# A change to a kernel

A Trainium2 kernel in Tile. Each change is traced through the code before it is run; then its result is given, and at the end why.

## The inputs

From the reference program:

~~~python
D_MODEL = 1024
BATCH = 1
SEQ = 256
DEPTH = 1
POOL_WINDOWS = (2, 4, 8, 16)
POOL_GROUPS = 4
POOL_GC = 64
POOL_W = POOL_GROUPS * POOL_GC
M_HEADS = 4
M_DH = 64
M_W = M_HEADS * M_DH
M_CONV = 4
M_CHUNK = 128
A_HEADS = 8
A_DH = 64
A_W = A_HEADS * A_DH
MOBA_BLOCK = 256
MOBA_TOPK = 3
Q_BLOCK = 128
MIX_W = POOL_W + M_W + A_W
OFF_MQK = POOL_W
OFF_MV = OFF_MQK + 2 * M_W
OFF_MO = OFF_MV + M_W
OFF_MI = OFF_MO + M_W
OFF_MF = OFF_MI + M_HEADS
OFF_A = OFF_MF + M_HEADS
IN_W = OFF_A + 3 * A_W
D_FF = 2816
FFN_CONV = 3
EPS = 1e-6
kernel_name = 'hybrid_pool_mlstm_moba_convffn'
_drawn_inputs = setup_inputs
def setup_inputs(seed: int = 0) -> dict:
    key = jax.random.key(seed)
    ks = jax.random.split(key, 18)
    nrm = jax.random.normal
    f32 = jnp.float32
    return {
        'x': nrm(ks[0], (BATCH, SEQ, D_MODEL), f32),
        'ln1_g': 1.0 + 0.02 * nrm(ks[1], (DEPTH, D_MODEL), f32),
        'w_in': nrm(ks[2], (DEPTH, D_MODEL, IN_W), f32) * D_MODEL ** -0.5,
        'pool_w': nrm(ks[3], (DEPTH, POOL_GROUPS, POOL_GC, POOL_GC), f32) * POOL_GC ** -0.5,
        'pool_scale': 1.0 + 0.1 * nrm(ks[4], (DEPTH, POOL_W), f32),
        'm_conv': nrm(ks[5], (DEPTH, M_CONV, 2 * M_W), f32) * M_CONV ** -0.5,
        'm_b_i': 0.1 * nrm(ks[6], (DEPTH, M_HEADS), f32),
        'm_b_f': jnp.linspace(3.0, 6.0, M_HEADS, dtype=f32)[None, :] + 0.01 * nrm(ks[7], (DEPTH, M_HEADS), f32),
        'm_norm_g': 1.0 + 0.02 * nrm(ks[8], (DEPTH, M_W), f32),
        'a_q_g': 1.0 + 0.02 * nrm(ks[9], (DEPTH, A_DH), f32),
        'a_k_g': 1.0 + 0.02 * nrm(ks[10], (DEPTH, A_DH), f32),
        'w_out': nrm(ks[11], (DEPTH, MIX_W, D_MODEL), f32) * MIX_W ** -0.5,
        'ln2_g': 1.0 + 0.02 * nrm(ks[12], (DEPTH, D_MODEL), f32),
        'w_up': nrm(ks[13], (DEPTH, D_MODEL, 2 * D_FF), f32) * D_MODEL ** -0.5,
        'ffn_conv': nrm(ks[14], (DEPTH, FFN_CONV, 2 * D_FF), f32) * FFN_CONV ** -0.5,
        'w_down': nrm(ks[15], (DEPTH, D_FF, D_MODEL), f32) * D_FF ** -0.5,
    }
def setup_inputs(seed=0):
    import zlib
    import numpy as np
    out = dict(_drawn_inputs(seed))
    spreads = {}
    factors = {'ln1_g': 3.854,
     'm_b_i': 195.212,
     'm_norm_g': 29.081,
     'a_q_g': 8.0,
     'a_k_g': 8.0,
     'ln2_g': 4.284}
    for name, (base, spread) in spreads.items():
        noise = np.random.default_rng([zlib.crc32(name.encode()), seed]).standard_normal(out[name].shape)
        drawn = base * np.exp(spread * noise) if base else spread * noise
        out[name] = __import__('jax').numpy.asarray(drawn.astype(out[name].dtype))
    for name, factor in factors.items():
        out[name] = (out[name] * factor).astype(out[name].dtype)
    return out
~~~

## The kernel

This version passes the check below. Parts that the changes do not touch are left out, as marked.

~~~python
from contextlib import ExitStack
import numpy as np
import concourse.bass as bass
import concourse.tile as tile
from concourse import mybir
from concourse._compat import with_exitstack
F32 = mybir.dt.float32
F32R = mybir.dt.float32r
BF16 = mybir.dt.bfloat16
AF = mybir.ActivationFunctionType
ALU = mybir.AluOpType
AX = mybir.AxisListType
P = 128
S = 256
D = 1024
KT = D // P
NT = S // P
# ... lines 18 to 21 left out
WIN = (2, 4, 8, 16)
# ... lines 23 to 35 left out
PLACE = {
# ... lines 37 to 41 left out
    7): 3.064854, ("sa", 1): 3.1, ("of", 0, 5): 3.25, ("of", 1, 5): 3.3, ("hi", 1, 0): 3.4, ("of", 0, 6): 3.45,
    ("lo", 1, 0): 3.5, ("hi", 1, 1): 3.55, ("lo", 1, 1): 3.6, ("of", 1, 6): 3.65, ("of", 0, 7): 3.7, ("of", 1,
    7): 3.75, ("sa", 2): 3.8, ("sa", 3): 3.85, ("hi", 1, 2): 3.9, ("lo", 1, 2): 3.92, ("h", 3): 3.934091, ("l",
    3): 3.95, ("hi", 1, 3): 4.667, "n1s": 5.06357, "sum": 5.16357, "setup": 5.29657, ("hi", 2, 0): 5.465431,
    "ld": 5.510634, ("lo", 1, 3): 5.56357, "n1g": 6.375886, "n1n": 6.376586, ("lo", 2, 0): 6.442435, ("hi", 2,
    1): 6.443135, ("of", 1): 6.502359, ("vi", 0): 6.667, ("lo", 2, 1): 6.702359, ("hi", 3, 0): 7.751561, ("vi",
    1): 7.8, ("lo", 3, 0): 9.2, ("of", 0): 9.4, "pg": 9.6, "ga": 9.8, "gain": 10.2, "gm": 10.4, "rbt":
    10.465689, "rb": 10.466389, "gs": 10.6, "bm": 10.8, ("hi", 3, 1): 11.2, ("lo", 3, 1): 11.4, ("hi", 4, 0):
    12.6, "br": 12.641628, ("hi", 5, 0): 12.657334, "gc": 12.8, ("hi", 4, 1): 12.891099, ("hi", 5, 1):
    12.891799, ("cz", "mq", 0): 13.25, ("lo", 4, 0): 13.5, ("cz", "mq", 1): 13.667496, "gco": 13.75, ("lo", 5,
    0): 14.5, ("cy", "mq", 0): 16.22563, ("hi", 6, 1): 16.431567, ("cy", "mq", 1): 16.681567, ("hi", 6, 0):
    16.900324, "gce": 17.336131, ("lo", 4, 1): 17.536131, ("ct", "mq", 0): 18.923608, ("lo", 6, 1): 19.123608,
    ("ct", "mq", 1): 19.333, ("lo", 5, 1): 19.356876, ("hi", 7, 0): 19.573608, ("cz", "mk", 0): 19.756439,
    ("hi", 7, 1): 19.974283, ("lo", 6, 0): 20.129047, ("cz", "mk", 1): 20.129747, ("cy", "mk", 0): 20.210096,
# ... lines 56 to 85 stand in the diff
    "B", 0): 42.929, ("ex", "B", 0): 43.2, ("pt", "A", 1, 1): 43.4, ("PT", "A", 1, 0): 43.6, ("av", "B", 1):
    44.066788, ("S", "B", 1): 44.121934, ("lo", 12, 0): 44.333, ("mx", "B", 1): 44.667, ("pt", "A", 1, 0): 45.5,
    ("av", "A", 1): 45.947298, ("O", "A", 0): 46.25, ("O", "A", 1): 46.375, ("hi", 14, 1): 46.625, ("lo", 14,
    1): 46.829552, ("lo", 12, 1): 46.875, ("ex", "B", 1): 48.333, ("dv", "B", 1): 48.667, ("oh", "A", 1):
    49.333, ("dv", "B", 0): 49.867136, ("ol", "A", 1): 50.077, ("da", "B", 1): 50.154, ("PT", "B", 1, 0):
    50.231, ("hi", 14, 0): 50.308, ("lo", 13, 1): 50.385, ("da", "B", 0): 50.462, ("PT", "B", 0, 0): 50.538,
    ("oh", "A", 0): 50.846, ("PT", "B", 0, 1): 50.905698, ("ol", "A", 0): 50.923, ("PT", "B", 1, 1): 50.982698,
    ("pt", "B", 0, 0): 51.1, ("lo", 14, 0): 51.169245, ("pt", "B", 1, 1): 51.2, ("pt", "B", 0, 1): 51.242237,
    ("pt", "B", 1, 0): 51.3, ("hi", 16, 0): 51.4, ("O", "B", 0): 51.6, ("lo", 16, 0): 51.7, ("hi", 15, 0):
    51.868274, ("O", "B", 1): 51.9, ("lo", 15, 0): 52.333, ("oh", "B", 0): 52.667, ("oh", "B", 1): 53.25, ("ol",
    "B", 1): 53.5, ("ol", "B", 0): 53.75, ("hi", 16, 1): 57.06196, ("hi", 15, 1): 58.81196, ("lo", 16, 1):
    59.06196, ("lo", 15, 1): 59.31196, "n2a": 61.227888, "n2t": 61.561888, "n2r": 62.144888, "n2f": 62.5, "n2e":
    62.75, "n2b": 63.05,
}
SPLITS = (4.6, 5.6, 7.6, 9.6, 10.6, 11.6, 12.6, 13.6, 14.6, 16.6)
IN_UNITS = ["of", "vi", "mq", "mk", "A0", "A1", "pool", "B0", "B1", "V0", "V1"]
PAIRS = {"A": ("akA", "aqA"), "B": ("akB", "aqB"), "V": ("avA", "avB")}
OUT_K = [0, 2, 4, 6]
N_IN = len(IN_UNITS)
N_OUT = len(OUT_K)
N_DOWN = D_FF // 256
U_OUT = N_IN
U_UP = U_OUT + N_OUT
# ... lines 109 to 115 stand in the diff
Q_MC = Q_G2 + KT
Q_PS = Q_MC + 16
Q_GQ = Q_PS + 2
Q_GK = Q_GQ + 1
Q_BI = Q_GK + 1
Q_BF = Q_BI + 1
Q_FC = Q_BF + 1
Q_END = Q_FC + 3 * 2 * NPAIR
@with_exitstack
def kernel_body(
    ctx: ExitStack,
    tc: tile.TileContext,
# ... lines 128 to 134 left out
):
    nc = tc.nc
    cpool = ctx.enter_context(tc.tile_pool(name="cpool", bufs=1))
    wpool = ctx.enter_context(tc.tile_pool(name="wpool", bufs=3))
    first_half = ExitStack()
    tpool = first_half.enter_context(tc.tile_pool(name="tpool", bufs=2))
    dpool = ctx.enter_context(tc.tile_pool(name="dpool", bufs=1, space=bass.MemoryType.DRAM))
    psum = ctx.enter_context(tc.tile_pool(name="psum", bufs=4, space=bass.MemoryType.PSUM))
    mix = ExitStack()
    psum_m = mix.enter_context(tc.tile_pool(name="psum_m", bufs=4, space=bass.MemoryType.PSUM))
    mpool = first_half.enter_context(tc.tile_pool(name="mpool", bufs=1))
    ctx.enter_context(tc.manual_schedule())
# ... lines 147 to 153 stand in the diff
        return psum.tile(shape, F32, tag="aux", name=name, bufs=4)
    hi_t, lo_t, raw_t, home = {}, {}, {}, {}
    more_raw = []
    def unit_cols(u):
        return UMAX if u < N_IN and IN_UNITS[u] in ("vi", "of") else 2048
    s_far, s_raw = {}, {}
    later = [(U_DOWN + i, x) for i in range(N_DOWN) for x in range(1 + (i in SEVEN))]
    def load(u, at=None):
        x = 0
        if u >= U_DOWN:
            if not later:
                return
            u, x = later.pop(0)
        n = 2048 if x else 3 * 512 if u - U_DOWN in SEVEN else unit_cols(u)
        raw = at
        if at is None:
            raw = wpool.tile([P, UMAX], F32, tag="raw", name=f"{('raw', 'sum')[x]}{u}", bufs=RAW_BUFS)
        home[u, x] = at
# ... lines 172 to 180 left out
    def split_hi(u, part, parts):
        if u not in hi_t:
            hi_t[u] = wpool.tile([P, SLOT], F32R, tag="hi", name=f"hi{u}", bufs=HL_BUFS)
        n = unit_cols(u)
        s = slice(part * n // parts, (part + 1) * n // parts)
        nc.scalar.activation(hi_t[u][:, s], raw_t[u][:, s], AF.Copy)
    def split_lo(u, part, parts):
        if u not in lo_t:
            lo_t[u] = wpool.tile([P, SLOT], F32R, tag="lo", name=f"lo{u}", bufs=HL_BUFS)
        n = unit_cols(u)
        s = slice(part * n // parts, (part + 1) * n // parts)
# ... lines 192 to 200 left out
    ones = mpool.tile([P, P], F32, name="ones")
    par = cpool.tile([P, Q_END], F32, name="par")
    con = mpool.tile([P, C_END], F32, name="con")
    nc.gpsimd.memset(ones, 1.0)
    nc.gpsimd.affine_select(ident, ones, [[-1, P]], ALU.is_equal, 0.0, base=0, channel_multiplier=1)
    head = [wpool.tile([P, UMAX], F32, tag="raw", name=f"head{q}", bufs=RAW_BUFS) for q in range(2)]
# ... lines 207 to 211 left out
        return blocks[k // 4][:, k % 4, S:]
    raw_t[1] = wpool.tile([P, UMAX], F32, tag="raw", name="raw1", bufs=RAW_BUFS)
    def first_load(p):
        a, b = PARTS[p]
        c = slice(KT * (a > 0) + HB * a, KT + HB * b)
        d = slice(KT * (0 < a < 4) + HB * (a % 4), KT * (a < 4) + HB * (a % 4 + b - a))
        nc.sync.dma_start(head[a // 4][:, d], xt[:, c])
    for p in range(len(PARTS)):
        first_load(p)
    for a in (0, 4):
        c = slice(a * UMAX // KT, (a + 4) * UMAX // KT)
        nc.sync.dma_start(raw_t[1][:, c], wg[:, c])
# ... lines 224 to 230 stand in the diff
    def table(name):
        nc.scalar.preload_act_table_set(name)
    def hi_lo(hi, lo, src):
        nc.scalar.activation(hi, src, AF.Copy)
        nc.vector.tensor_sub(lo, src, hi.bitcast(F32))
    def rsqrt(v, shape, tag):
        r = tpool.tile(shape, F32, tag=f"{tag}r0", name=f"{tag}r0")
        t = tpool.tile(shape, F32, tag=f"{tag}nt", name=f"{tag}nt")
        nc.scalar.activation(t, v, AF.Ln)
        nc.scalar.activation(r, t, AF.Exp, scale=-0.5)
        nc.vector.scalar_tensor_tensor(t, r, -0.5, r, op0=ALU.mult, op1=ALU.mult)
        nc.vector.tensor_mul(t, t, v)
# ... lines 243 to 247 left out
    def norm_square(t, c, parts, tag):
        if c == 0:
            sst[t] = tpool.tile([P, parts], F32, tag=f"ss{parts}", name=f"{tag}ss{t}")
# ... lines 251 to 253 left out
    def norm_sum(t, tag):
        ss = sst[t]
        v = tpool.tile([P, 1], F32, tag="ssv", name=f"{tag}v{t}")
# ... lines 257 to 260 left out
    def norm_apply(t, tag):
        r = rsqrt(sst[t], [P, 1], "row")
        xn = big(f"{tag}xn{t}")
        for c in range(2):
            s = slice(c * 512, c * 512 + 512)
# ... lines 266 to 272 left out
    def norm_transpose(t, tag):
        if t:
            up_t["r", t] = aux([P, 512], f"upr{t}")
        pts = [aux([P, 3, P], f"{tag}pt{t}_{b}") for b in range(3)]
# ... lines 277 to 279 left out
    def norm_evict(t, pts, g, ks=range(KT)):
        for k in [NORM_ORDER[i] for i in ks]:
            dh = h_hi[:, k, t * P:(t + 1) * P]
            dl = h_lo[:, k, t * P:(t + 1) * P]
            pt = pts[k // 3][:, k % 3, :]
            nc.scalar.activation(dh, pt, AF.Copy, scale=g[:, k:k + 1])
            nc.vector.scalar_tensor_tensor(dl, pt, g[:, k:k + 1], dh.bitcast(F32), op0=ALU.mult, op1=ALU.subtract)
# ... lines 287 to 296 left out
    def product_rows(u, dst, t, ks=range(KT)):
        hw, lw = operand(hi_t, u), operand(lo_t, u)
        ts_ = slice(t * P, (t + 1) * P)
        for two in zip(ks[::2], ks[1::2]):
            for k in two:
                nc.tensor.matmul(dst, h_hi[:, k, ts_], hw[:, k, :], start=k == 0, stop=False)
                nc.tensor.matmul(dst, h_lo[:, k, ts_], hw[:, k, :], start=False, stop=False)
            for k in two:
# ... lines 305 to 313 left out
    h_fb = wpool.tile([P, SLOT], F32, tag="hi", name="h_f", bufs=HL_BUFS)
    h_f = h_fb[:, :KT * S].rearrange("p (k c) -> p k c", c=S)
    sq1 = wpool.tile([P, SLOT], F32, tag="lo", name="sq1", bufs=HL_BUFS)[:, :KT * S]
    sqk = sq1.rearrange("p (k c) -> p k c", c=S)
    rb = mpool.tile([P, S], F32, name="rb")
# ... lines 319 to 321 left out
    def first_hi(q):
        ks = slice(*QUARTERS[q])
        nc.scalar.activation(h_hi[:, ks, :], h_f[:, ks, :], AF.Copy)
    def first_lo(q):
        ks = slice(*QUARTERS[q])
# ... lines 327 to 332 left out
    n1v = tpool.tile([P, NT], F32, tag="n1v", name="n1v")
    def first_square(q):
        ks = slice(*QUARTERS[q])
# ... lines 336 to 346 left out
    def first_factors():
        r = newton("n1")
        for t in range(NT):
            r_t[t] = r[:, t:t + 1]
            diag = mid(f"diag{t}", P)
# ... lines 352 to 358 left out
    def factors():
        nc.scalar.activation(rb, r_t["b"], AF.Copy)
    pieces = {}
    def put(key, f, *after, at=None):
        place = PLACE.get(key, at)
        if place is None:
            place = max(pieces[a][0] for a in after) + STEP
        for a in after:
            assert pieces[a][0] < place, (key, a)
        pieces[key] = (place, f, after)
    mix_hi = mpool.tile([P, KT, S], F32R, name="mix_hi")
    mix_lo = mpool.tile([P, KT, S], F32R, name="mix_lo")
    mask = mpool.tile([P, S], F32, name="mask")
    mb = mpool.tile([P, 3, 4, P], F32, name="mb")
    gg = mpool.tile([P, 1], F32, name="gg")
    v_aug = mpool.tile([P, NT, 4, 65], F32, name="v_aug")
    gates = mpool.tile([P, NT, 8], F32, name="gates")
    gm = mpool.tile([P, NT, 256], F32, name="gm")
    rows = mpool.tile([4, 2, S], F32, name="rows")
    cols = mpool.tile([P, NT, 8], F32, name="cols")
    av = mpool.tile([P, NT, 512], F32, name="av")
    ps_t, sb = {}, {}
# ... lines 381 to 388 left out
    def setup_gain():
        nc.vector.scalar_tensor_tensor(gg, pcol(Q_GQ), 0.125, pcol(Q_GK), op0=ALU.mult, op1=ALU.mult)
# ... lines 391 to 395 left out
    def bulk_pair(name, t, half):
# ... lines 397 to 402 left out
        dst, ts_ = ps_t[name[0], t], slice(t * P, (t + 1) * P)
# ... lines 404 to 418 left out
            nc.tensor.matmul(ps_t["of", t], h_f[:, k, t * P:(t + 1) * P], wk(k), start=k == 0, stop=k == KT - 1)
    def evict_of(t):
        ps = ps_t["of", t]
        nc.scalar.activation(gates[:, t, 4:8], ps[:, 256:260], AF.Copy, scale=r_t[t])
        nc.scalar.activation(gm[:, t, :], ps[:, :256], AF.Copy, scale=r_t[t])
    def evict_vi(t):
        ps = ps_t["vi", t]
        nc.scalar.activation(gates[:, t, 0:4], ps[:, 256:260], AF.Copy, scale=r_t[t])
        nc.scalar.activation(v_aug[:, t, :, :64], ps[:, :256].rearrange("p (h e) -> p h e", e=64), AF.Copy,
                             scale=r_t[t])
    def conv_z(name, j):
        z = tpool.tile([P, S], F32, tag="cz", name=f"{name}z{j}")
        nc.vector.tensor_mul(z, ps_t[name, j], rb)
        sb["z", name, j] = z
    def conv_y(name, j):
        y = mpool.tile([P, S], F32, name=f"{name}T{j}")
        nc.scalar.activation(y, sb["z", name, j], AF.Copy, scale=pcol(Q_MC + (0 if name == "mq" else 2) + j + 12))
        sb[name, j] = y
# ... lines 437 to 444 left out
    def sigmoids():
# ... lines 446 to 448 left out
        for key in QK:
            sb["sg", key] = mid("sg")
# ... lines 451 to 456 left out
    def guess(key, v, shape, tag):
        r = tpool.tile(shape, F32, tag=f"{tag}r0", name=f"{tag}r0")
        t = tpool.tile(shape, F32, tag=f"{tag}nt", name=f"{tag}nt")
        nc.scalar.activation(t, v, AF.Ln)
        nc.scalar.activation(r, t, AF.Exp, scale=-0.5)
# ... lines 462 to 468 left out
    def head_squares(name, t):
        sq = mid(f"{name}sq{t}")
        nc.scalar.activation(sq, ps_t[name, t], AF.Square, scale=r_t[t])
        sb["sq", name, t] = sq
    def head_sums(name, t):
        if t == 0:
            sb["ss", name] = tpool.tile([P, NT, 4], F32, tag=name[:2] + "ss", name=f"{name}ss")
# ... lines 476 to 482 left out
    def evict_q(name, t):
        q = mid(f"{name}{t}")
        nc.scalar.activation(q, ps_t[name, t], AF.Copy, scale=r_t[t])
# ... lines 486 to 493 left out
    def evict_k(g, t):
        k = mid(f"kn{g}{t}")
# ... lines 496 to 499 left out
    def qk_t(name):
        pt = aux([P, 2, S], f"{name}T")
        for j in range(2):
            for t in range(NT):
                nc.tensor.transpose(pt[:, j, t * P:(t + 1) * P], sb["row", name, t][:, j * P:(j + 1) * P], ident)
        ps_t["T", name] = pt
    def qk_out(name, j):
        y = mpool.tile([P, S], F32, name=f"{name}T{j}")
        nc.scalar.activation(y, ps_t["T", name][:, j, :], AF.Copy, scale=gg if name[1] == "k" else 1.0)
        sb[name, j] = y
    def evict_av(name, t):
        c = 256 * (name == "avB")
        nc.scalar.activation(av[:, t, c:c + 256], ps_t[name, t], AF.Copy, scale=r_t[t])
# ... lines 513 to 520 left out
    def gate_logs():
        fa = mid("fa")[:4, :]
        nc.scalar.activation(fa, ps_t["pg"][:, 1, :], AF.Abs, bias=b_f)
        nc.scalar.activation(fa, fa, AF.Exp, scale=-1.0)
        nc.scalar.activation(fa, fa, AF.Ln, bias=1.0)
        sb["fa"] = fa
    def gate_min():
        sb["mn"] = mid("mn")[:4, :]
        nc.vector.tensor_scalar(sb["mn"], ps_t["pg"][:, 1, :], b_f, 0.0, op0=ALU.add, op1=ALU.min)
    def gate_scans():
        mr = mid("mr", 384)[:4, :]
        nc.vector.tensor_tensor_scan(gc, sb["mn"], sb["fa"], 0.0, op0=ALU.add, op1=ALU.subtract)
        nc.vector.scalar_tensor_tensor(ar, ps_t["pg"][:, 0, :], b_i, gc, op0=ALU.add, op1=ALU.subtract)
        nc.vector.tensor_tensor_scan(mr[:, P:], ar, ar, 0.0, op0=ALU.max, op1=ALU.max)
        nc.vector.tensor_copy(mr[:, :P], mr[:, S:])
        nc.vector.tensor_add(gc, gc, mr[:, P:])
        sb["mr"] = mr
    def spread_max():
        sb["far"] = dpool.tile([3, 4, P], F32, name="far")
        nc.sync.dma_start(sb["far"].rearrange("b h c -> h b c"), sb["mr"].rearrange("h (b c) -> h b c", c=P))
# ... lines 541 to 551 left out
    def gate_cols_exp():
        nc.scalar.activation(cols[:, :, 4:8], ps_t["mcols"][:, :, 4:8], AF.Exp, scale=-1.0)
    def decay(h):
        e = mb[:, :, h, :]
        nc.scalar.activation(e[:, 1:], e[:, 1:], AF.Exp, bias=cols[:, 0, h:h + 1], scale=-1.0)
        nc.scalar.activation(e[:, 0], e[:, 0], AF.Exp, bias=cols[:, 1, h:h + 1], scale=-1.0)
        sb["wt", h] = e
    def mscore_t(j):
        for half in range(2):
            ps_t["mS", 2 * j + half] = aux([P, 3, P], f"mS{2 * j + half}")
        q, k = sb["mq", j], sb["mk", j]
        for s, o in ((0, slice(1, 3)), (1, 0)):
            for half in range(2):
                hs = slice(64 * half, 64 * half + 64)
                nc.tensor.matmul(ps_t["mS", 2 * j + half][:, o], k[hs, s * P:(s + 1) * P], q[hs, s * P:],
                                 start=True, stop=True)
    def mscore(h):
        e = sb["wt", h]
        nc.vector.scalar_tensor_tensor(e, ps_t["mS", h], 0.125, e, op0=ALU.mult, op1=ALU.mult)
    def mnum_t(t):
        pn = aux([P, 4, 65], f"num{t}")
        for h in range(4):
            e = sb["wt", h]
# ... lines 575 to 580 left out
    def mnum(t):
        pn = ps_t["num", t]
        num, den = pn[:, :, :64], pn[:, :, 64]
        rho = tpool.tile([P, 4], F32, tag="rho", name=f"rho{t}")
# ... lines 585 to 587 left out
        hm = mid(f"hm{t}").rearrange("p (h e) -> p h e", e=64)
        nc.vector.tensor_tensor(hm, num, rho.unsqueeze(2).to_broadcast([P, 4, 64]), op=ALU.mult)
        sb["hm", t] = hm
    def mnum_squares(t):
        sq = mid(f"hsq{t}").rearrange("p (h e) -> p h e", e=64)
        nc.scalar.activation(sq, sb["hm", t], AF.Square)
        sb["hsq", t] = sq
    def mnum_sums(t):
        v = tpool.tile([P, 4], F32, tag="hv", name=f"hv{t}")
# ... lines 597 to 599 left out
    def mnum_guess(t):
        guess(("hm", t), sb["hv", t], [P, 4], "hm")
    def mnorm(t):
        hm, r = sb["hm", t], newton(("hm", t))
        nc.vector.tensor_tensor(hm, hm, r.unsqueeze(2).to_broadcast([P, 4, 64]), op=ALU.mult)
        hf = hm.rearrange("p h e -> p (h e)")
        nc.vector.tensor_mul(hf, hf, gm[:, t, :])
        sb["hf", t] = hf
    def mout_t(t):
        pt = aux([P, 2, P], f"hmT{t}")
        for j in range(2):
            nc.tensor.transpose(pt[:, j, :], sb["hf", t][:, j * P:(j + 1) * P], ident)
        ps_t["hmT", t] = pt
    def out_hi(dst, key):
        nc.scalar.activation(mix_hi[dst], ps_t[key], AF.Copy)
    def out_lo(dst, key):
        nc.vector.tensor_sub(mix_lo[dst], ps_t[key], mix_hi[dst].bitcast(F32))
    spans = ((0, slice(0, P)), (1, slice(P, 384)))
    def score_t(g, j):
        q, k = sb["aq" + g, j], sb["ak" + g, j]
        pss = [aux([P, 384], f"S{g}{j}{half}") for half in range(2)]
        for o, t in ((slice(0, P), slice(0, P)), (slice(P, 384), slice(P, S))):
            for half in range(2):
                hs = slice(64 * half, 64 * half + 64)
                nc.tensor.matmul(pss[half][:, o], q[hs, t], k[hs, :t.stop], start=True, stop=True)
        ps_t["S", g, j] = pss
    def prob_max(g, j):
        pss, rq = ps_t["S", g, j], sb["rq", g]
        mx = tpool.tile([P, 2, NT], F32, tag="mx", name=f"mx{g}{j}")
        pr = big(f"pr{g}{j}")[:, :768].rearrange("p (h c) -> p h c", c=384)
        sb["pr", g, j] = pr
        for half in range(2):
            for t, s in spans:
                nc.vector.tensor_tensor_reduce(pr[:, half, s], pss[half][:, s], mask[:, P - P * t:], 1.0, 3 * NEG,
                                               op0=ALU.add, op1=ALU.max, accum_out=mx[:, half, t:t + 1])
        for half in range(2):
            nc.vector.scalar_tensor_tensor(mx[:, half, :], mx[:, half, :], -1.0, rq[:, :, 2 * j + half],
                                           op0=ALU.mult, op1=ALU.mult)
        sb["mx", g, j] = mx
    def prob_exp(g, j):
        pr, rq, mx = sb["pr", g, j], sb["rq", g], sb["mx", g, j]
        sm = tpool.tile([P, 2, NT], F32, tag="sm", name=f"sm{g}{j}")
        for half in range(2):
            for t, s in spans:
                nc.scalar.activation(pr[:, half, s], pr[:, half, s], AF.Exp, bias=mx[:, half, t:t + 1],
                                     scale=rq[:, t, 2 * j + half:2 * j + half + 1],
# ... lines 646 to 652 left out
    def prob_div_act(g, j):
        pr, sm = sb["pr", g, j]
        for t, s in spans:
            nc.scalar.activation(pr[:, 0, s], pr[:, 0, s], AF.Copy, scale=sm[:, 0, t:t + 1])
    def probs_t(g, j, half):
        pr = sb["pr", g, j][0]
        pt = aux([P, 384], f"PT{g}{j}{half}")
        for c in range(0, 384, P):
            nc.tensor.transpose(pt[:, c:c + P], pr[:, half, c:c + P], ident)
        ps_t["PT", g, j, half] = pt
    def probs_sb(g, j, half):
        p = mid(f"pts{g}{j}{half}", 384)
        if half:
            nc.vector.tensor_copy(p, ps_t["PT", g, j, half])
        else:
            nc.scalar.activation(p, ps_t["PT", g, j, half], AF.Copy)
        sb["PT", g, j, half] = p
    def attn_t(g, j):
        tix = 2 * (g == "B") + j
        po = aux([P, S], f"O{g}{j}")
        for s in range(2):
            for half in range(2):
                hd = slice((2 * tix + half) * 64, (2 * tix + half) * 64 + 64)
                o, pts = po[64 * half:64 * half + 64, :], sb["PT", g, j, half]
                if s == 0:
                    nc.tensor.matmul(o, av[:, 0, hd], pts[:, :S], start=True, stop=False)
                else:
# ... lines 680 to 701 stand in the diff
        nc.tensor.matmul(py, con[:, C_PW + j * P:C_PW + (j + 1) * P], sb["pld", j], start=True, stop=True)
        ps_t["ply", j] = py
    def pool_hi(j):
        nc.scalar.activation(mix_hi[:, j, :], ps_t["ply", j], AF.Copy, scale=pcol(Q_PS + j))
    def pool_lo(j):
        nc.vector.scalar_tensor_tensor(mix_lo[:, j, :], ps_t["ply", j], pcol(Q_PS + j),
                                       mix_hi[:, j, :].bitcast(F32), op0=ALU.mult, op1=ALU.subtract)
    acc = {}
    def rows_product(u, lhs, kk, first, last, t, cs=(0, 1), ks=(0, 1), sub=(0, 512)):
        hw = hi_t[u][:, :2048].rearrange("p (k c) -> p k c", c=D)
        lw = lo_t[u][:, :2048].rearrange("p (k c) -> p k c", c=D)
        tok = slice(t * P, (t + 1) * P)
# ... lines 714 to 725 left out
    def residual(t, c):
        s = slice(c * 512, c * 512 + 512)
        nc.vector.tensor_add(xs[:, t, s], acc[t, c], xs[:, t, s])
    def do(f, *a):
        return lambda: f(*a)
    NP = len(PARTS)
    for p in range(NP):
        put(("f", p), do(first_full, p), at=2 * p - 11)
        for t in range(NT):
            put(("of", t, p), do(of_rows, t, p), ("f", p), *([("of", t, p - 1)] if p else []),
                *([("of", 0, p)] if t else [("of", 1, p - 1)] if p else []), at=2 * p - 9.5 + 0.2 * t)
    for q in range(4):
        f = [("f", p) for p in range(*QUARTERS[q])]
        put(("h", q), do(first_hi, q), *f, at=2 * q - 8.5)
        put(("l", q), do(first_lo, q), ("h", q), at=2 * q - 8)
    for q in range(4):
        put(("hi", 1, q), do(split_hi, 1, q, 4), at=(-0.5, 0, 4.4, 4.5)[q])
        put(("lo", 1, q), do(split_lo, 1, q, 4), ("hi", 1, q), at=(0.5, 1, 4.45, 4.55)[q])
    for q in range(4):
        put(("sq", q), do(first_square, q), at=2 * q - 8.45)
    put("ld", next_loads, ("of", 1, NP - 1), *((n, q) for n in ("h", "l", "sq") for q in range(4)), at=0.5)
    for n in range(4):
        put(("sa", n), do(first_add, n),
            *((("sq", 2 * n), ("sq", 2 * n + 1)) if n < 2 else (("sa", 0), ("sa", 1)) if n == 2 else (("sa", 2),)),
            at=(-5.5, -1.2, -1, 3.94)[n])
    put("n1s", first_sums_t, ("sa", 3), at=4.55)
    put("sum", first_mean, "n1s", at=4.65)
    n = 4
    done, part = {}, {}
    for name in IN_UNITS[1:]:
        two = name[0] in PAIRS
        f = bulk_pair if two else bulk_rows if name == "vi" else bulk_cols
        order = [(0, 0), (0, 1), (1, 0), (1, 1)]
        for j, half in sorted(order, key=lambda o: o[::-1]) if two or name == "vi" else order:
            put(("b", n), do(f, name, j, half), at=n)
            for m in PAIRS[name[0]] if two else (name,):
# ... lines 762 to 765 left out
    for i, t in OUT_ORDER:
        for k in range(2):
            put(("b", n), do(w_out, i, t, k), at=n)
            done["wo", i, t] = ("b", n)
            n += 1
    for c in range(2):
        for i in (2, 3):
            for k in range(2):
                put(("b", n), do(w_out, i, 1, k, (c,)), at=n)
# ... lines 775 to 777 left out
    for u in range(2, U_UP + 2):
        for q in range(2):
            at = SPLITS[h] if h < len(SPLITS) else SPLITS[-1] + 2 * (h - len(SPLITS) + 1)
            put(("hi", u, q), do(split_hi, u, q, 2), at=at)
            put(("lo", u, q), do(split_lo, u, q, 2), ("hi", u, q), at=at + 1)
            h += 1
    put("n1g", lambda: guess("n1", n1v, [P, NT], "n1"), "sum", at=4.7)
    put("n1n", do(first_factors), "n1g", at=4.8)
# ... lines 786 to 788 left out
        put(("of", t), do(evict_of, t), "n1n", ("of", t, NP - 1))
        put(("vi", t), do(evict_vi, t), "n1n", done["vi", t])
    put("setup", setup, at=8.2)
    put("gain", setup_gain, at=8.2)
    put("pg", gates_t, ("of", 0), ("of", 1), ("vi", 0), ("vi", 1))
    put("ga", gate_logs, "pg")
    put("gm", gate_min, "pg")
    put("gs", gate_scans, "ga", "gm")
    put("bm", spread_max, "gs")
    put("br", spread_back, "bm", "setup")
    put("gc", gate_cols_t, "gs")
    put("gco", gate_cols, "gc")
# ... lines 801 to 807 stand in the diff
        for j in range(2):
            put(("cz", name, j), do(conv_z, name, j), "rb", done[name, j])
            put(("cy", name, j), do(conv_y, name, j), ("cz", name, j))
            put(("ct", name, j), do(conv_taps, name, j), ("cy", name, j))
    put("sig", sigmoids, ("of", 0), ("of", 1), *(("ct", *k) for k in QK))
    for k in QK:
        put(("si", k), do(silu, k), "sig")
    for t in range(NT):
        put(("gg", t), do(gate_gain, t), "sig")
    for h in range(4):
        put(("wt", h), do(decay, h), "br", "gco")
    for j in range(2):
        put(("mS", j), do(mscore_t, j), ("si", ("mq", j)), ("si", ("mk", j)))
        for h in (2 * j, 2 * j + 1):
            put(("me", h), do(mscore, h), ("mS", j), ("wt", h))
    for t in range(NT):
        put(("mN", t), do(mnum_t, t), *(("me", h) for h in range(4)), ("vi", 0), ("vi", 1), "setup")
        put(("md", t), do(mnum, t), ("mN", t), "gce")
        put(("mq2", t), do(mnum_squares, t), ("md", t))
        put(("mr", t), do(mnum_sums, t), ("mq2", t))
        put(("ml", t), do(mnum_guess, t), ("mr", t))
        put(("mn", t), do(mnorm, t), ("ml", t), ("gg", t))
        put(("mT", t), do(mout_t, t), ("mn", t))
        dst = (slice(None), slice(2, 4), slice(t * P, (t + 1) * P))
        put(("mh", t), do(out_hi, dst, ("hmT", t)), ("mT", t))
        put(("mlo", t), do(out_lo, dst, ("hmT", t)), ("mh", t))
    for g in "AB":
        for name in ("ak" + g, "aq" + g):
            for t in range(NT):
                put(("hq", name, t), do(head_squares, name, t), "n1n", done[name, t])
                put(("hs", name, t), do(head_sums, name, t), ("hq", name, t))
                if name[1] == "q":
                    put(("qe", name, t), do(evict_q, name, t), "n1n", done[name, t])
            put(("hm", name), do(head_mean, name), ("hs", name, 0), ("hs", name, 1))
            put(("hg", name), do(head_guess, name), ("hm", name))
        put(("kn", g), do(k_norm, g), ("hg", "ak" + g))
        for t in range(NT):
            put(("ke", g, t), do(evict_k, g, t), ("kn", g))
        put(("qn", g), do(q_norm, g), ("hg", "aq" + g))
        put(("kT", g), do(qk_t, "ak" + g), ("ke", g, 0), ("ke", g, 1))
        put(("qT", g), do(qk_t, "aq" + g), ("qe", "aq" + g, 0), ("qe", "aq" + g, 1))
        for j in range(2):
            put(("ko", g, j), do(qk_out, "ak" + g, j), ("kT", g), "gain")
            put(("qo", g, j), do(qk_out, "aq" + g, j), ("qT", g))
        for j in range(2):
            put(("S", g, j), do(score_t, g, j), ("ko", g, j), ("qo", g, j), "setup")
            put(("mx", g, j), do(prob_max, g, j), ("S", g, j), ("qn", g))
            put(("ex", g, j), do(prob_exp, g, j), ("mx", g, j))
            put(("dv", g, j), do(prob_div, g, j), ("ex", g, j))
            put(("da", g, j), do(prob_div_act, g, j), ("dv", g, j))
            for half in range(2):
                put(("PT", g, j, half), do(probs_t, g, j, half), ("dv", g, j) if half else ("da", g, j))
                put(("pt", g, j, half), do(probs_sb, g, j, half), ("PT", g, j, half))
# ... lines 861 to 863 left out
    for g in "AB":
        for j in range(2):
            tix = 2 * (g == "B") + j
            dst = (slice(None), 4 + tix, slice(None))
            put(("O", g, j), do(attn_t, g, j), ("pt", g, j, 0), ("pt", g, j, 1), ("av", g, 0), ("av", g, 1))
# ... lines 869 to 878 left out
    made = ((("pll", 0), ("pll", 1)), (("mlo", 0), ("mlo", 1)), (("ol", "A", 0), ("ol", "A", 1)),
            (("ol", "B", 0), ("ol", "B", 1)))
    for n in range(4, n_end):
        if n < 8:
            half = part[n][1]
            need(("b", n), *(("lo", 1, q) for q in range(2 * half, 2 * half + 2)),
                 *(("l", q) for q in range(2 * half + 2)))
        elif n < 44:
            need(("b", n), ("lo", *part[n]))
        elif n < 56:
            i, t = OUT_ORDER[(n - 44) // 2]
            need(("b", n), ("lo", U_OUT + i, n % 2), *(made[i][t:t + 1] if i == 1 else made[i]))
# ... lines 891 to 896 left out
    put("n2a", lambda: [norm2_add(0, 0), norm2_add(0, 1), norm_scale(0, "n2")], done["wo", 3, 0],
        at=n_end - 4 + 0.5)
    put("n2t", do(norm2_transpose, 0), "n2a", at=n_end - 2 + 0.3)
    put("n2e", lambda: norm_evict(0, n2[0], g2), "n2t", at=n_end - 2 + 0.5)
    put("n2r", do(residual, 1, 0), ("b", n_end - 5), "n2a", at=n_end - 2 + 0.4)
    put("n2f", do(split_hi, U_UP + 2, 0, 4), ("hi", U_UP + 1, 1), at=n_end - 1 + 0.4)
    put("n2b", do(norm_square, 1, 0, 2, "n2"), "n2r", "n2e", at=n_end - 1 + 0.5)
# ... lines 904 to 906 left out
    def up_rows(t, ks):
        if t == 0 and ks[0] == 0:
            up_t["r", t] = mm([P, 512], f"upr{t}")
        ts_ = slice(t * P, (t + 1) * P)
# ... lines 911 to 917 left out
    def up_rows_out(t):
        up_r[t] = a_sv[:, 2 * t:2 * t + 2, :].rearrange("p j t -> p (j t)")
        nc.scalar.activation(up_r[t], up_t["r", t], AF.Copy)
# ... lines 921 to 940 left out
    fpool = ctx.enter_context(tc.tile_pool(name="fpool", bufs=1))
# ... lines 942 to 944 left out
    slot = {2 * i + k: 2 * n + k for n, i in enumerate(SEVEN) for k in range(2)}
    upool = ctx.enter_context(tc.tile_pool(name="upool", bufs=1))
    def pair(name):
        return upool.tile([P, 2 * S], F32, tag="pair", name=name, bufs=3)
    def one(name):
        return upool.tile([P, S], F32, tag="one", name=name, bufs=4)
    for n in range(MORE_RAW):
        more_raw.append(upool.tile([P, 2048], F32, name=f"more_raw{n}"))
# ... lines 953 to 963 left out
    psum_u = ctx.enter_context(tc.tile_pool(name="psum_u", bufs=2, space=bass.MemoryType.PSUM))
    def up(i, half):
        u = U_UP + i
        w = operand((hi_t, lo_t)[half], u)
        if half == 0:
            up_t[i] = psum_u.tile([P, 2, 2 * S], F32, tag="up", name=f"up{i}", bufs=2)
# ... lines 970 to 977 left out
    def up_sum(i):
        ps = up_t[i]
        zl = pair(f"zl{i}").rearrange("p (j t) -> p j t", t=S)
        nc.scalar.activation(zl, ps[:, :, S:], AF.Copy)
# ... lines 982 to 984 left out
    def up_last(i):
        for j in range(2):
            n = 10 + 2 * i + j
            y_t[i, j] = one(f"fy{i}{j}") if i > 1 else a_sv[:, n, :]
            nc.scalar.activation(y_t[i, j], up_t[i][j], AF.Copy, scale=pcol(Q_FC + i + NPAIR * j + 4 * NPAIR))
# ... lines 990 to 1002 left out
    def up_out_hi(i):
        n = P if i in slot and i % 2 == 0 else S
        nc.scalar.activation(a_hi[:, i, :n], y_t[i, 1][:, :n], AF.Copy)
# ... lines 1006 to 1010 left out
    def far_step(i, n):
        b = w[U_DOWN + i].rearrange("p (b c) -> p b c", c=512)
        at, src, block = ((slice(0, 1), b, 0), (slice(1, 3), b, 2), (slice(3, 4), b, 1), (slice(0, 2), b, 3),
                          (slice(2, 3), s_far[i], 0), (slice(3, 4), s_far[i], 2))[n]
        nc.gpsimd.dma_start(s_far[i][:, at, :], src[:, block:block + 1, :].to_broadcast([P, at.stop - at.start, 512]),
# ... lines 1016 to 1096 left out
    def down_seven(i):
        if i == SEVEN[0]:
            for a, b in ((1, 5), (6, 7)):
                m = psum_u.tile([P, 2, 2 * S], F32, tag="up", name=f"m{a}{b}", bufs=2)
# ... lines 1101 to 1108 left out
    def half_hl(h, l, src, s):
        nc.scalar.activation(h[:, s], src, AF.Copy)
        nc.vector.tensor_sub(l[:, s], src, h[:, s].bitcast(F32))
    def sums(i):
        u = U_DOWN + i
        raw, s = raw_t[u], s_raw[i]
        hi_t[u], p_hi[i] = (wpool.tile([P, SLOT], F32R, tag="hi", name=f"{n}{u}", bufs=HL_BUFS) for n in ("hi", "ph"))
        lo_t[u], p_lo[i] = (wpool.tile([P, SLOT], F32R, tag="lo", name=f"{n}{u}", bufs=HL_BUFS) for n in ("lo", "pl"))
# ... lines 1117 to 1119 left out
        halves = slice(0, 768), slice(768, 1536)
        if d:
            d[0]()
        nc.scalar.activation(hi_t[u][:, halves[0]], raw[:, halves[0]], AF.Copy)
        nc.vector.tensor_sub(lo_t[u][:, halves[0]], raw[:, halves[0]], hi_t[u][:, halves[0]].bitcast(F32))
        yield
        nc.scalar.activation(hi_t[u][:, halves[1]], raw[:, halves[1]], AF.Copy)
# ... lines 1127 to 1134 left out
        half_hl(p_hi[i], p_lo[i], s[:, :D], slice(0, D))
        hi_lo(*s_hl[i], a_sv[:, 2 * n:2 * n + 2, :].rearrange("p k t -> p (k t)"))
        half_hl(p_hi[i], p_lo[i], s[:, D:2048], slice(D, 2 * D))
        load_next(u, 1)
        yield
    def prepare(i):
        if i in SEVEN:
            for _ in sums(i):
# ... lines 1143 to 1146 left out
    def combine():
        x = [[xs[:, t, c * 512:c * 512 + 512] for c in range(2)] for t in range(NT)]
        m1, v = pair("m1"), pair("mv")
        nc.scalar.activation(m1, m_t[1], AF.Copy)
# ... lines 1151 to 1158 left out
    def finish(t, c, sub=(0, 512), queue=nc.sync):
        s = slice(c * 512 + sub[0], c * 512 + sub[1])
# ... lines 1161 to 1165 left out
    first = sums(SEVEN[0])
# ... lines 1167 to 1177 left out
    for i in range(N_DOWN):
        pairs.append(pairs[-1] + 1 + (i in SEVEN))
    ready = 3
    for i in range(LAST[0]):
        while ready < N_DOWN and pairs[ready + 1] - HL_BUFS <= pairs[i]:
# ... lines 1183 to 1200 left out
    for h, (sub, queue) in enumerate((((0, 256), nc.scalar), ((256, 512), nc.sync))):
        acc[1, 1] = psum_u.tile([P, 2, 2 * S], F32, tag="up", name=f"tail{h}", bufs=2)[:, 0]
# ... lines 1203 to 1205 left out
def _units(w_in, w_out, w_up, w_down):
    off = {"mq": 256, "mk": 512, "aqA": 1288, "aqB": 1544, "akA": 1800, "akB": 2056, "avA": 2312, "avB": 2568,
# ... lines 1208 to 1214 left out
    w = np.zeros((N_UNITS, P, 2048), np.float32)
    for u, n in enumerate(IN_UNITS):
        if n in off:
            w[u] = cols(w_in[:, off[n]:off[n] + 256])
        elif n[0] in PAIRS:
            r = slice(512 * int(n[1]), 512 * int(n[1]) + 512)
            w[u] = quad(np.concatenate([w_in[r, off[m]:off[m] + 256] for m in PAIRS[n[0]]], 1))
    wf = np.concatenate([w_in[:, 1024:1280], w_in[:, 1284:1288]], 1)
    wg = cols(np.concatenate([w_in[:, 768:1024], w_in[:, 1280:1284]], 1))
    for i, kk in enumerate(OUT_K):
        w[U_OUT + i] = rows(w_out[kk * P:(kk + 2) * P])
    up = [np.concatenate([w_up[:, i * P:(i + 1) * P], w_up[:, D_FF + i * P:D_FF + (i + 1) * P]], 1)
          for i in range(NPAIR)]
    for i in range(2):
        w[U_UP + i] = quad(np.concatenate(up[:2], 1)[512 * i:512 * i + 512])
# ... lines 1230 to 1236 left out
def _params(v):
    p = np.zeros((P, Q_END), np.float32)
    p[:, Q_G2:Q_G2 + KT] = v["ln2_g"][0].reshape(KT, P).T
    p[:, Q_MC:Q_MC + 16] = v["m_conv"][0].reshape(16, P).T
    p[:, Q_PS:Q_PS + 2] = v["pool_scale"][0].reshape(2, P).T
    p[:64, Q_GQ] = p[64:, Q_GQ] = v["a_q_g"][0]
    p[:64, Q_GK] = p[64:, Q_GK] = v["a_k_g"][0]
    p[:4, Q_BI] = v["m_b_i"][0]
    p[:4, Q_BF] = v["m_b_f"][0]
    p[:, Q_FC:Q_FC + 6 * NPAIR] = v["ffn_conv"][0].reshape(6 * NPAIR, P).T
    return p
def _xt(v, wf):
    b = np.concatenate([v["x"][0].T.reshape(KT, P, S), wf.reshape(KT, P, HB - S)], 2)
    return np.ascontiguousarray(np.concatenate([v["ln1_g"][0].reshape(KT, P).T,
# ... lines 1251 to 1261 stand in the diff
    return c
def kernel(**inputs):
    import concourse.bacc as _bacc
    import concourse.tile as _tile
    from concourse.bass_utils import run_bass_kernel_spmd as _run
    v = {k: np.asarray(a) for k, a in inputs.items()}
    w, wf, wg = _units(v["w_in"][0], v["w_out"][0], v["w_up"][0], v["w_down"][0])
    arrays = {
        "in_x": v["x"][0], "in_w": w, "in_wg": wg, "in_xt": _xt(v, wf), "in_params": _params(v),
        "in_consts": _consts(v),
    }
    nc = _bacc.Bacc("TRN2", target_bir_lowering=False, num_devices=1)
    args = [nc.dram_tensor(n, a.shape, F32, kind="ExternalInput").ap() for n, a in arrays.items()]
    args.append(nc.dram_tensor("out_y", (S, D), F32, kind="ExternalOutput").ap())
# ... lines 1276 to 1279 left out
~~~

## The check

Each version is built for the chip and then run in the instruction-level simulator with its race detector on. The run must end, and the outputs must be finite and agree with the reference within bounds. A version can fail by a data race, a semaphore race, a deadlock, NaN or inf, wrong values, a read of memory that it has not written, or a refusal by the build. The simulator fills memory that was never written with NaN and refuses most reads of bytes that still belong to an earlier tile. Tile gives a tile its slot at its first write; tiles of one tag take their slots in the order in which the code first writes them, while other ready work may be reordered; a deadlock over slots is found when the kernel is built. The race detector takes semaphore waits and drains, with what follows from them, as order. Queue order serves between TensorE's matmuls and transposes, except in the row-tile case below; on another engine it does not order a compute instruction's write after an earlier compute instruction's read, whatever the distance. It also counts as data races, when nothing orders them, two engines on one PSUM bank and 32-partition quadrant, reads included; two matmuls from different row tiles of one tiling mode into one bank and quadrant; and two Pool instructions in which different Q7 cores both read or both write the same 16 partitions, the cores being counted from each operand's start partition. A wait on an engine's compute instruction covers its earlier compute instructions. Most reads of SBUF or PSUM bytes last written under another tensor's name are refused, padding included.

## Change 1, to the kernel above

~~~diff
--- before.py
+++ after.py
@@ -56,30 +56,30 @@
     ("cy", "mk", 1): 20.553096, ("ct", "mk", 0): 21.286, ("ct", "mk", 1): 21.429, "sig": 21.571, ("hi", 8, 0):
     21.695816, ("lo", 7, 0): 21.696516, ("si", ("mk", 0)): 21.76009, ("si", ("mq", 0)): 21.857, ("hq", "akA",
     0): 22.557677, ("si", ("mk", 1)): 22.558377, ("si", ("mq", 1)): 22.649106, ("lo", 7, 1): 22.667, ("gg", 1):
-    23.363106, "bs": 23.429, ("wt", 3): 23.571, ("wt", 2): 23.714, ("gg", 0): 24.714, ("hq", "aqA", 1):
-    24.820418, ("hq", "akA", 1): 24.857, ("plz", 0): 25.071, ("mS", 0): 25.143, ("wt", 0): 25.280511, ("hq",
-    "aqA", 0): 25.281211, ("hs", "akA", 0): 25.319364, ("qe", "aqA", 0): 25.338098, ("mS", 1): 25.357, ("hs",
-    "akA", 1): 25.429, ("hm", "akA"): 25.5, ("hg", "akA"): 25.571, ("qe", "aqA", 1): 25.740981, ("me", 2):
-    25.786, ("me", 0): 25.801288, ("kn", "A"): 25.857, ("ke", "A", 0): 25.929, ("ke", "A", 1): 26.2, ("wt", 1):
-    26.4, ("me", 3): 26.539857, ("me", 1): 26.6, ("hi", 10, 0): 26.8, ("plz", 1): 27.671124, ("kT", "A"):
-    28.077, ("hi", 8, 1): 28.231, ("ko", "A", 0): 28.308, ("hs", "aqA", 0): 28.385, ("qT", "A"): 28.462, ("hs",
-    "aqA", 1): 28.538, ("mN", 0): 28.615, ("qo", "A", 1): 28.692, ("hm", "aqA"): 28.769, ("ko", "A", 1): 28.846,
-    ("md", 0): 28.923, ("hg", "aqA"): 29.1, ("lo", 8, 0): 29.2, ("qo", "A", 0): 29.3, ("S", "A", 0): 29.430955,
-    ("qn", "A"): 29.7, ("mx", "A", 0): 29.8, ("hi", 9, 0): 29.819585, ("hi", 9, 1): 29.837926, ("S", "A", 1):
-    29.850134, ("mx", "A", 1): 29.9, ("lo", 8, 1): 30.125, ("lo", 9, 0): 30.25, ("mN", 1): 30.375, ("ex", "A",
-    0): 30.625, ("md", 1): 30.875, ("ex", "A", 1): 31.5, ("dv", "A", 1): 32.2, ("mq2", 1): 32.4, ("lo", 9, 1):
-    32.877487, ("mq2", 0): 33.333, ("mr", 1): 33.733215, ("mr", 0): 33.975695, ("ml", 1): 34.286, ("hi", 11, 0):
-    34.344179, ("dv", "A", 0): 34.344879, ("lo", 10, 0): 34.429, ("hq", "akB", 0): 34.451695, ("qe", "aqB", 0):
-    34.571, ("hs", "akB", 0): 34.613683, ("mn", 1): 34.714, ("qe", "aqB", 1): 35.222, ("da", "A", 0): 35.333,
-    ("hq", "akB", 1): 35.556, ("hs", "akB", 1): 35.667, ("ml", 0): 35.750007, ("hm", "akB"): 35.778, ("hq",
-    "aqB", 1): 35.889, ("lo", 11, 0): 36.083, ("hq", "aqB", 0): 36.167, ("PT", "A", 0, 1): 36.25, ("qT", "B"):
-    36.333, ("pt", "A", 0, 1): 36.483143, ("ply", 1): 36.5, ("hg", "akB"): 36.542704, ("kn", "B"): 36.543404,
-    ("hs", "aqB", 0): 36.833, ("ke", "B", 0): 36.917, ("hi", 11, 1): 37.167, ("ke", "B", 1): 37.5, ("qo", "B",
-    0): 37.567146, ("hi", 10, 1): 37.567846, ("plh", 1): 37.667, ("pll", 1): 37.833, ("hs", "aqB", 1): 38.333,
-    ("PT", "A", 0, 0): 38.5, ("mT", 1): 38.667, ("mn", 0): 38.785611, ("kT", "B"): 39.111, ("qo", "B", 1):
-    39.222, ("mh", 1): 39.405301, ("hi", 12, 1): 39.464752, ("ko", "B", 0): 39.499666, ("mlo", 1): 39.556,
-    ("lo", 10, 1): 39.667, ("hi", 13, 1): 39.778, ("pt", "A", 0, 0): 40.129899, ("hi", 13, 0): 40.667, ("ply",
-    0): 41.01191, ("hm", "aqB"): 41.167, ("lo", 11, 1): 41.5, ("hg", "aqB"): 41.640284, ("S", "B", 0):
+    23.363106, ("wt", 3): 23.571, ("wt", 2): 23.714, ("gg", 0): 24.714, ("hq", "aqA", 1): 24.820418, ("hq",
+    "akA", 1): 24.857, ("plz", 0): 25.071, ("mS", 0): 25.143, ("wt", 0): 25.280511, ("hq", "aqA", 0): 25.281211,
+    ("hs", "akA", 0): 25.319364, ("qe", "aqA", 0): 25.338098, ("mS", 1): 25.357, ("hs", "akA", 1): 25.429,
+    ("hm", "akA"): 25.5, ("hg", "akA"): 25.571, ("qe", "aqA", 1): 25.740981, ("me", 2): 25.786, ("me", 0):
+    25.801288, ("kn", "A"): 25.857, ("ke", "A", 0): 25.929, ("ke", "A", 1): 26.2, ("wt", 1): 26.4, ("me", 3):
+    26.539857, ("me", 1): 26.6, ("hi", 10, 0): 26.8, ("plz", 1): 27.671124, ("kT", "A"): 28.077, ("hi", 8, 1):
+    28.231, ("ko", "A", 0): 28.308, ("hs", "aqA", 0): 28.385, ("qT", "A"): 28.462, ("hs", "aqA", 1): 28.538,
+    ("mN", 0): 28.615, ("qo", "A", 1): 28.692, ("hm", "aqA"): 28.769, ("ko", "A", 1): 28.846, ("md", 0): 28.923,
+    ("hg", "aqA"): 29.1, ("lo", 8, 0): 29.2, ("qo", "A", 0): 29.3, ("S", "A", 0): 29.430955, ("qn", "A"): 29.7,
+    ("mx", "A", 0): 29.8, ("hi", 9, 0): 29.819585, ("hi", 9, 1): 29.837926, ("S", "A", 1): 29.850134, ("mx",
+    "A", 1): 29.9, ("lo", 8, 1): 30.125, ("lo", 9, 0): 30.25, ("mN", 1): 30.375, ("ex", "A", 0): 30.625, ("md",
+    1): 30.875, ("ex", "A", 1): 31.5, ("dv", "A", 1): 32.2, ("mq2", 1): 32.4, ("lo", 9, 1): 32.877487, ("pla",
+    0): 33., ("mq2", 0): 33.333, ("mr", 1): 33.733215, ("mr", 0): 33.975695, ("pla", 1): 34., ("ml", 1): 34.286,
+    ("hi", 11, 0): 34.344179, ("dv", "A", 0): 34.344879, ("lo", 10, 0): 34.429, ("hq", "akB", 0): 34.451695,
+    ("qe", "aqB", 0): 34.571, ("hs", "akB", 0): 34.613683, ("mn", 1): 34.714, ("qe", "aqB", 1): 35.222, ("da",
+    "A", 0): 35.333, ("hq", "akB", 1): 35.556, ("hs", "akB", 1): 35.667, ("ml", 0): 35.750007, ("hm", "akB"):
+    35.778, ("hq", "aqB", 1): 35.889, ("lo", 11, 0): 36.083, ("hq", "aqB", 0): 36.167, ("PT", "A", 0, 1): 36.25,
+    ("qT", "B"): 36.333, ("pt", "A", 0, 1): 36.483143, ("ply", 1): 36.5, ("hg", "akB"): 36.542704, ("kn", "B"):
+    36.543404, ("hs", "aqB", 0): 36.833, ("ke", "B", 0): 36.917, ("hi", 11, 1): 37.167, ("ke", "B", 1): 37.5,
+    ("qo", "B", 0): 37.567146, ("hi", 10, 1): 37.567846, ("plh", 1): 37.667, ("pll", 1): 37.833, ("hs", "aqB",
+    1): 38.333, ("PT", "A", 0, 0): 38.5, ("mT", 1): 38.667, ("mn", 0): 38.785611, ("kT", "B"): 39.111, ("qo",
+    "B", 1): 39.222, ("mh", 1): 39.405301, ("hi", 12, 1): 39.464752, ("ko", "B", 0): 39.499666, ("mlo", 1):
+    39.556, ("lo", 10, 1): 39.667, ("hi", 13, 1): 39.778, ("pt", "A", 0, 0): 40.129899, ("hi", 13, 0): 40.667,
+    ("ply", 0): 41.01191, ("hm", "aqB"): 41.167, ("lo", 11, 1): 41.5, ("hg", "aqB"): 41.640284, ("S", "B", 0):
     41.676097, ("ko", "B", 1): 41.842097, ("qn", "B"): 42.080097, ("hi", 12, 0): 42.152097, ("av", "A", 0):
     42.214, ("mx", "B", 0): 42.286, ("PT", "A", 1, 1): 42.357, ("da", "A", 1): 42.399139, ("lo", 13, 0): 42.429,
     ("mT", 0): 42.571, ("mh", 0): 42.643, ("mlo", 0): 42.714, ("plh", 0): 42.786, ("pll", 0): 42.857, ("av",
@@ -109,7 +109,8 @@
 U_DOWN = U_UP + NPAIR
 N_UNITS = U_DOWN + N_DOWN
 C_RCNT = 0
-C_MN = C_RCNT + 2 * S
+C_INV = C_RCNT + 2 * 16
+C_MN = C_INV + 2
 C_PW = C_MN + 256
 C_END = C_PW + 2 * P
 Q_G2 = 0
@@ -147,7 +148,7 @@
     def big(name):
         return tpool.tile([P, D], F32, tag="big", name=name, bufs=3)
     def mid(name, n=S):
-        return tpool.tile([P, 384], F32, tag="mid", name=name, bufs=7)[:, :n]
+        return tpool.tile([P, 384], F32, tag="mid", name=name, bufs=6)[:, :n]
     def mm(shape, name):
         return psum_m.tile(shape, F32, tag="mm", name=name, bufs=4)
     def aux(shape, name):
@@ -224,7 +225,6 @@
     load(2)
     nc.sync.dma_start(par, params)
     nc.sync.dma_start(con, consts)
-    rcnt = con[:, :C_MN].rearrange("p (j c) -> p j c", c=S)
     g2 = par[:, Q_G2:Q_G2 + KT]
     def pcol(c):
         return par[:, c:c + 1]
@@ -680,22 +680,28 @@
                     nc.tensor.matmul(o[:, P:], av[:, 1, hd], pts[:, S:], start=False, stop=True)
         ps_t["O", g, j] = po
     def pool_z(j):
-        z = mid(f"plz{j}", 16 + S)
-        nc.gpsimd.memset(z[:, :16], 0.0)
+        z, *two = [mpool.tile([P, 16 + S], F32, name=f"pl{n}{j}") for n in "zab"]
+        for tile_ in (z, *two):
+            nc.gpsimd.memset(tile_[:, :16], 0.0)
         nc.vector.tensor_mul(z[:, 16:], ps_t["pool", j], rb)
-        low, high = WIN[2 * j], WIN[2 * j + 1]
-        cur, width = z, 1
-        while width < high:
-            nxt = mid(f"plz{j}{width}", 16 + S)
-            nc.gpsimd.memset(nxt[:, :16], 0.0)
-            r = slice(0, P) if 2 * width <= low else slice(64, P)
-            nc.gpsimd.tensor_add(nxt[r, 16:], cur[r, 16:], cur[r, 16 - width:16 + S - width])
-            if 2 * width > low:
-                nc.gpsimd.tensor_copy(nxt[:64, 16:], cur[:64, 16:])
-            cur, width = nxt, 2 * width
-        d = mid(f"pld{j}")
-        nc.gpsimd.tensor_mul(d, cur[:, 16:], rcnt[:, j, :])
-        nc.gpsimd.tensor_sub(d, d, z[:, 16:])
+        sums, width = [z], 1
+        for n in range(2 + 2 * j):
+            r = slice(64 * (n == 1 + 2 * j), P)
+            cur = sums[-1]
+            sums.append(two[n % 2])
+            nc.gpsimd.tensor_add(two[n % 2][r, 16:], cur[r, 16:], cur[r, 16 - width:16 + S - width])
+            width *= 2
+        sb["plz", j], sb["pls", j] = z, sums[-2:]
+        for h in range(2):
+            r = slice(64 * h, 64 * h + 64)
+            few = sums[h - 2][r, 16:32]
+            nc.gpsimd.tensor_mul(few, few, con[r, C_RCNT + 16 * j:C_RCNT + 16 * j + 16])
+    def pool_mean(j):
+        d = sb["pls", j][1][:, 16:]
+        for h in range(2):
+            r = slice(64 * h, 64 * h + 64)
+            nc.scalar.activation(d[r, :], sb["pls", j][h][r, 16:], AF.Copy, scale=con[r, C_INV + j:C_INV + j + 1])
+        nc.gpsimd.tensor_sub(d, d, sb["plz", j][:, 16:])
         sb["pld", j] = d
     def pool_t(j):
         py = aux([P, S], f"ply{j}")
@@ -801,7 +807,8 @@
     put("gce", gate_cols_exp, "gc")
     for j in range(2):
         put(("plz", j), do(pool_z, j), "rb", "setup", done["pool", j])
-        put(("ply", j), do(pool_t, j), ("plz", j), at=(27.9, 23.9)[j])
+        put(("pla", j), do(pool_mean, j), ("plz", j))
+        put(("ply", j), do(pool_t, j), ("pla", j), at=(27.9, 23.9)[j])
         put(("plh", j), do(pool_hi, j), ("ply", j))
         put(("pll", j), do(pool_lo, j), ("plh", j))
     for name in ("mq", "mk"):
@@ -1251,11 +1258,12 @@
                                                 b.transpose(1, 0, 2).reshape(P, KT * HB)], 1))
 def _consts(v):
     c = np.zeros((P, C_END), np.float32)
-    t = np.arange(S) + 1.0
+    t = np.arange(16) + 1.0
     for g in range(4):
-        b = C_RCNT + S * (g // 2)
+        b = C_RCNT + 16 * (g // 2)
         r = slice(64 * (g % 2), 64 * (g % 2) + 64)
-        c[r, b:b + S] = 1.0 / np.minimum(t, WIN[g])
+        c[r, b:b + 16] = WIN[g] / np.minimum(t, WIN[g])
+        c[r, C_INV + g // 2] = 1.0 / WIN[g]
         b = C_PW + P * (g // 2) + 64 * (g % 2)
         c[r, b:b + 64] = v["pool_w"][0, g]
     c[:, C_MN:C_MN + 256] = v["m_norm_g"][0][None]
~~~

### Trace

1. The diff, hunk by hunk.
 - `PLACE`: drops `"bs"`, adds `("pla", 0): 33.` and `("pla", 1): 34.`; the remaining entries are re-wrapped.
 - Constants: `C_RCNT` keeps 2×16 columns, a new `C_INV` has 2, `C_MN` and `C_PW` move down; `C_END` goes 1024 → 546.
 - `mid`: tag "mid" goes from 7 slots to 6.
 - The view `rcnt` is removed.
 - `pool_z`: six `mpool` tiles `plz/pla/plb{0,1}` of [128, 272] replace the mids; the window sums alternate on Pool; the first 16 columns are rescaled from `con`.
 - `pool_mean`: new; two ScalarE copies with a pointer scale, then a Pool subtract.
 - Puts: `pla` sits between `plz` and `ply`.
 - `_consts`: 16 ratios `WIN/min(t, WIN)` per group and `1/WIN`.

2. Window sums, j=0: `for n in range(2 + 2 * j)` has two trips. At n=0, `r = slice(64 * (0 == 1), P)` is 0:128, and a = z + z shifted by 1, window 2. At n=1, r is 64:128, and b = a + a shifted by 2, window 4. `sums[-2:]` is [a, b]: rows 0:64 of a hold window 2, rows 64:128 of b hold window 4, as `WIN` asks.
 For j=1: n=0 gives a = window 2, n=1 gives b = window 4, n=2 gives a = window 8 (reads b shifted by 4), n=3 on 64:128 gives b = window 16 (reads a shifted by 8). The list is [z, a, b, a, b], so the last two are window 8 in a and window 16 in b. No trip writes the tile it reads. The lowest column read is 16−8 = 8, in the memset prefix.

3. Are the scaled values right? Row h reads `C_RCNT + 16*j`, filled by g = 2j+h at the same rows. Column t becomes sum·WIN/min(t, WIN), then `scale=con[r, C_INV + j...]` multiplies by 1/WIN, leaving sum/min(t, WIN). Beyond t=16 every window is full, so plain 1/WIN is right. The scale is a power of two, hence no rounding concern.

4. Are bytes read before they are written? `for tile_ in (z, *two)` memsets columns 0:16 of all partitions of all three; the VectorE multiply fills z[:, 16:]. At j=0, b[0:64, 16:] is never filled by Pool, but `pool_mean` at h=0 writes `d[0:64]` from a[0:64] before the subtract reads d whole. At h=1 the activation is in place on b[64:128]. `sb["pld", j] = d` is then fully written under the `plb` name before `pool_t` reads it. Reads of `con` follow its single whole DMA.

5. Do six tiles share one slot, since `mpool` has `bufs=1` and no tag is given? `conv_y` calls `mpool.tile([P, S], F32, name=f"{name}T{j}")` from one variable, and `mscore_t` needs several of those live together. Distinct names therefore have their own slots; the six new names are distinct.

6. Pool ordering. For operands starting at partition 64, cores are counted from that start, so 64:80 is served by core 0 there and by core 4 in a full-range operation. The Trainium skill's GPSIMD page says consecutive Pool instructions are no barrier between cores and a semaphore wait is needed. At j=0, n=1 reads a written by n=0, a RAW for which Tile makes a wait; that wait also covers the memsets and the read of z. At j=1, n=3 has a RAW on n=2's a, so its wait covers n=1's write of b and n=1's read of a by other cores. The h=1 multiply keeps the start partition of the last add. The closing subtract goes back to full range, but it waits for the activations, which themselves wait for those multiplies.

7. One Pool pair remains: the h=1 multiply of j=0 on 64:128, and the full-range memsets of j=1 (place 27.67). They touch different tiles, so no dependency shows in the code. Would shared partitions alone count? In the old body `nc.gpsimd.memset(nxt[:, :16], 0.0)` over 128 partitions stood directly before the add at 64:128, whose RAW pointed to an instruction before that memset and whose columns were disjoint. That pair was accepted. A residual doubt stays.

8. Does tag "mid" run dry with 6? Live tiles in place order, free-slot reuse: akA0, aqA1 and akA1 squares by 24.857 make 3; aqA0 square at 25.281 makes 4; `hs akA 0` leaves 3; `qe aqA 0` 4; `hs akA 1` 3; `qe aqA 1` 4; `ke A 0` 5; `ke A 1` at 26.2 makes 6. kT, hs and qT then free all six by 28.54.

9. The later stretch: hm0 and hm1 stay to mT, with two hsq: 4. After the `mr` pieces 2 remain; at 36.167 live are hm0, hm1, two `qe` rows and two aqB squares: 6. qT at 36.333 frees two, pts A01 makes 5, `hs aqB 0` leaves 4, `ke B 0` and `ke B 1` bring 6 at 37.5. `hs aqB 1`, mT 1 and kT then leave 2. pts A00, A11 and A10 come later and reach at most 4 with hm0 gone. `sigmoids` shows four; its left-out lines, and `conv_taps`, are not counted. The printed peak is exactly 6, without the old pool tiles that occupied slots until place 41.

10. Place checks: `assert pieces[a][0] < place` sees 25.071 < 33 < 41.01 and 27.67 < 34 < 36.5. No printed put uses "bs". No printed line uses `rcnt` after its removal; left-out lines are not judged.

11. Engine legality: Pool touches only SBUF; the VectorE multiply has one PSUM input; ScalarE scales by [64, 1] pointers on matching partitions, which the Trainium skill's ScalarE page allows. Change in unpadded tile bytes: +6·1088 − 1912 − 1536 = +3080 B per partition; the total cannot be formed.

12. Weighing: sums, constants and orders close. The riskiest new access is the Pool subtract over all partitions of `d` after Pool writes from start 64; `nc.scalar.activation(d[r, :], ...)` between them orders it. The six-slot mid tag is tight but closes on printed lines. The forecast is a pass, with the doubts of steps 7 and 11 remaining.

Verdict before the run: it passes the check (chance of passing: 77 in 100).

### Result

The version passed the check.

## Why change 1 passed

A near version deadlocked:

~~~text
DeadlockException: Deadlock detected!
Tile raw12_771 (needed by I-772, InstDMACopy from kernel.py::179) is waiting for a slot of tag 'raw' of pool 'wpool' (bufs=4); all of that tag's slots are held by raw10_472, raw11_539, raw8_453, raw9_478.
Tile knA0_628 (needed by I-629, InstTensorTensor from kernel.py::496) is waiting for a slot of tag 'mid' of pool 'tpool' (bufs=4); all of that tag's slots are held by aqA0_605, aqA1_619, aqAsq0_601, aqAsq1_566.
If the tiles on a line above must be live at the same time, raise bufs= for their tag or give some of them another tag.
  line 1284, in kernel: with _tile.TileContext(nc) as tc:
~~~

From that version to this one:

~~~diff
--- before.py
+++ after.py
@@ -149,5 +149,5 @@
         return tpool.tile([P, D], F32, tag="big", name=name, bufs=3)
     def mid(name, n=S):
-        return tpool.tile([P, 384], F32, tag="mid", name=name, bufs=4)[:, :n]
+        return tpool.tile([P, 384], F32, tag="mid", name=name, bufs=6)[:, :n]
     def mm(shape, name):
         return psum_m.tile(shape, F32, tag="mm", name=name, bufs=4)
~~~

The place most likely to break was the "mid" tag, cut to `bufs=6`. Counted in `PLACE` order, live tiles reach exactly six in group A. `aqAsq1`, `aqAsq0`, `aqA0` and `aqA1` are first written between 24.82 and 25.74 and stay held. `ke A 0` (25.929) and `ke A 1` (26.2) then add `knA0` and `knA1`. Nothing leaves until `kT` at 28.077, `hs aqA` at 28.385 and 28.538, and `qT` at 28.462. A second six stands at 36.167, and again at 37.5.

The near version differs only in `bufs=4`. Its message names exactly those four holders while `knA0` waits. Their releases stand later. `aqA0` and `aqA1` leave at `qT`, which follows `kT` on TensorE, and `kT` needs both kn tiles. The two squares leave at `hs aqA`, whose places come after `ke A 0`; the engines of both pieces are on left-out lines, so that they share one queue is inferred. Then the wait closes on itself. The `raw12` line is likely a consequence, since the raw splits come later in the blocked streams.

Moving the pool sums from "mid" to their own `mpool` names takes them out of this count. The slot rule comes from the message and from what the section on the check states of Tile; the count comes from the code. Within one j, Pool order holds as well: each add after the first of its j reads the tile that the add before it wrote, and `nc.scalar.activation(d[r, :], ...)` stands between the half-range writes and the full-range subtract.

The trace in hindsight. The forecast was right. Step 8 decided it: its peak, "`ke A 1` at 26.2 makes 6", names the four holders in the near version's message plus `knA0` and `knA1`. Step 9's second peak of six recounts correctly, and so does step 11's +3080 B (6528 − 1912 − 1536) in unpadded tile bytes. The pair in step 7 is not the only one of its kind: the h=1 multiply of j=1 on 64:128 and the full-range subtract of `pla 0` at 33 also touch different tiles, and no dependency between them shows in the printed lines. Step 5 inferred separate slots from how other names behave, step 7 went by the pair in the old body, and steps 8 to 10 left unprinted lines in `sigmoids`, `conv_taps` and elsewhere uncounted. The pass shows that the checker accepts the pair in step 7, not why, and closes the space sum that step 11 could not form. What the chip does with the pair in step 7 was not run.

To carry over. When a change lowers `bufs` of a shared tag under a manual schedule, list the tiles of that tag live at each first write in schedule order, and check that the peak fits and that no release stands behind the waiting tile.
